# A change to a kernel

A Trainium2 kernel in Tile for eight cores. Each change is traced through the code before it is run; then its result is given, and at the end why.

## The inputs

From the reference program:

~~~python
D_MODEL = 1024
BATCH = 1
SEQ = 1024
DEPTH = 1
GRID_W = 64
CTX_LEN = 256
MIX_W = D_MODEL
GDN_W = MIX_W // 2
GDN_DK = 128
GDN_DV = 128
GDN_HEADS = GDN_W // GDN_DV
SSM_W = MIX_W - GDN_W
SSM_HEADDIM = 64
SSM_HEADS = SSM_W // SSM_HEADDIM
SSM_GROUPS = 2
SSM_STATE = 128
SHORT_CONV = 3
CHUNK = 64
D_FF = ((8 * D_MODEL // 3 + 127) // 128) * 128
FFN_CONV = 3
EPS = 1e-6
GDN_SPLITS = (GDN_HEADS * GDN_DK, GDN_HEADS * GDN_DK, GDN_HEADS * GDN_DV, GDN_W, 2 * GDN_HEADS, 2 * GDN_HEADS)
SSM_SPLITS = (SSM_W, SSM_W, SSM_GROUPS * SSM_STATE, SSM_GROUPS * SSM_STATE, 2 * SSM_HEADS)
IN_DIM = sum(GDN_SPLITS) + sum(SSM_SPLITS)
GDN_CONV_CH = 2 * GDN_HEADS * GDN_DK + GDN_HEADS * GDN_DV
SSM_CONV_CH = SSM_W + 2 * SSM_GROUPS * SSM_STATE
kernel_name = 'hybrid_gdn_ssd_convglu_dit'
~~~

The reference program's inputs, by name, type and shape, before any split over the cores:

~~~text
x: bfloat16 [1, 1024, 1024]
c: bfloat16 [1, 1024]
ctx: bfloat16 [1, 256, 1024]
c_ctx: bfloat16 [1024]
w_ada: bfloat16 [1, 1024, 6144]
b_ada: bfloat16 [1, 6144]
norm1_g: bfloat16 [1, 1024]
w_in: bfloat16 [1, 1024, 3616]
gdn_conv_w: bfloat16 [1, 3, 1536]
gdn_A_log: bfloat16 [1, 2, 4]
gdn_dt_bias: bfloat16 [1, 2, 4]
gdn_norm_g: bfloat16 [1, 128]
ssm_conv_w: bfloat16 [1, 3, 1024]
ssm_conv_b: bfloat16 [1, 1024]
ssm_A_log: bfloat16 [1, 2, 8]
ssm_dt_bias: bfloat16 [1, 2, 8]
ssm_D: bfloat16 [1, 8]
ssm_norm_g: bfloat16 [1, 512]
w_out: bfloat16 [1, 1024, 1024]
norm2_g: bfloat16 [1, 1024]
ffn_w_gate: bfloat16 [1, 1024, 2816]
ffn_w_up: bfloat16 [1, 1024, 2816]
ffn_conv_w: bfloat16 [1, 3, 3, 2816]
ffn_conv_b: bfloat16 [1, 2816]
ffn_w_down: bfloat16 [1, 2816, 1024]
final_norm_g: bfloat16 [1024]
~~~

## The kernel

This version passes the check below. Parts that the changes do not touch are left out, as marked.

~~~python
import numpy as np
import ml_dtypes
import concourse.bass as bass
from concourse import mybir
from concourse.replica_groups import get_cc_xor_peer_info
BF = mybir.dt.bfloat16
F32 = mybir.dt.float32
AF = mybir.ActivationFunctionType
OP = mybir.AluOpType
GROUPS = [list(range(8))]
EPS = 1e-6
FT = (128, 128, 96)
# ... lines 13 to 22 left out
def _tables():
# ... lines 24 to 38 left out
    cb = np.concatenate(cols, axis=1).astype(ml_dtypes.bfloat16)
# ... lines 40 to 44 left out
def kernel(tc, ins, outs):
    nc = tc.nc
    V, A, T, G, SY = nc.vector, nc.scalar, nc.tensor, nc.gpsimd, nc.sync
# ... lines 48 to 61 left out
    with ExitStack() as es:
        cp = es.enter_context(tc.tile_pool(name="cp", bufs=1))
        pp = es.enter_context(tc.tile_pool(name="pp", bufs=8, space=bass.MemoryType.PSUM))
        wp = es.enter_context(tc.tile_pool(name="wp", bufs=1))
        mid = ExitStack()
        mp = mid.enter_context(tc.tile_pool(name="mp", bufs=1))
        def ps(dt=F32):
            if dt == F32:
                return pp.tile([128, 512], F32, name="psf", tag="ps")
            return pp.tile([128, 1024], BF, name="psb", tag="ps")
        def ct(shape, dt, name):
            return cp.tile(shape, dt, name=name)
        def mm(o, l, r, start, stop):
            T.matmul(o, l, r, start=start, stop=stop, skip_group_check=True)
        cb = ct([128, cb_np.shape[1]], BF, "cb")
        I = cb[:, 0:128]
        J = cb[:, 128:256]
        LE = cb[:, 256:384]
        SU = cb[:, 384:512]
        ONES = cb[:, 512:640]
        NEG = cb[:, 640:1152]
        M1 = cb[:, 1152:1280]
        LM = [cb[:, 1280 + 64 * i:1344 + 64 * i] for i in range(6)]
        Pm = ct([128, 128], BF, "Pm")
        hm = ct([128, 2], F32, "hm")
# ... lines 87 to 93 stand in the diff
        cvs_t = mp.tile([128, 3880], BF, name="cvs_t")
        gsend = cvs_t[:, 0:40].rearrange("p (j f) -> p j f", j=2)
        cva = cvs_t[:, 40:3880].rearrange("p (c f) -> p c f", c=6)
        cvr = [mp.tile([128, 1960 - 40 * i], BF, name=f"cvr{i}") for i in range(2)]
        cvbs = [cvr[0][:, 40:1960].rearrange("p (c f) -> p c f", c=3), cvr[1][:].rearrange("p (c f) -> p c f", c=3)]
        small = ct([128, 10, 4], F32, "small")
        xown = ct([128, 1024], BF, "xown")
        recv_t = ct([128, 8, 256], BF, "recv_t")
        gz = ct([128, 1024], BF, "gz")
        g1r = ct([128, 1024], BF, "g1r")
        g2r = ct([128, 1024], BF, "g2r")
        fgr = ct([128, 1024], BF, "fgr")
        nh = ct([128, 16], F32, "nh")
        nA = ct([128, 3], F32, "nA")
        V.memset(nh[:], -0.5)
        wg = wp.tile([128, 8, 352], BF, name="wg")
        wu = wp.tile([128, 8, 352], BF, name="wu")
        wo = wp.tile([128, 8, 1024], BF, name="wo")
        def span(n):
            if n == 0:
                return 0, slice(0, 128)
            if n == 1:
                return 1, slice(512, 640)
            if n < 6:
                return 0, slice((n - 1) * 128, n * 128)
            return 1, slice((n - 6) * 128, (n - 5) * 128)
        def gate(t, src=None):
            src = mods[:, 0, 0:1] if src is None else src
            V.tensor_copy(out=t, in_=src[0:t.shape[0]])
        def to_partner(c_, dst, src, sem):
            for arm in tc.SwitchCoreId([mybir.EngineType.Pool], n=128):
                peer = get_cc_xor_peer_info(arm.logical, 1)
                c_.remote_dma(dst, src, remote_sem=sem, pid=peer.peer_pid, routing_id=peer.peer_routing_id, dma_engine_mask=peer.peer_dma_mask)
                c_.wait_inc(sem, bin(peer.peer_dma_mask).count("1"), acquire=[dst])
        def rsq(o, ss, n, scale):
            V.tensor_scalar(out=o, in0=ss, scalar1=scale, scalar2=EPS, op0=OP.mult, op1=OP.add)
            G.tensor_tensor(out=o, in0=o, in1=nh[0:o.shape[0], 0:n], op=OP.pow)
        pzs = ExitStack()
# ... lines 132 to 137 stand in the diff
            junk = pa.tile([128, 1024], BF, name="junk")
            junkv = pa.tile([128, 1024], BF, name="junkv")
            rc = pa.tile([22, 128], BF, name="rc")
            rowsa = pa.tile([21, 128], BF, name="rowsa")
            rowsb = pa.tile([21, 128], BF, name="rowsb")
            xhl = pa.tile([2, 1024], BF, name="xhl")
            hx = pa.tile([128, 8, 642], BF, name="hx")
            win = pa.tile([128, 8, 6, 128], BF, name="win")
            wblk = pa.tile([128, 8, 32], BF, name="wblk")
            gc = cp.tile([128, 56], BF, name="gc")
            warm = pa.tile([128, 1], F32, name="warm")
            V.memset(warm[:], 0.0)
            A.activation(warm[:], warm[:], AF.Silu)
            SY.dma_start(out=rc[0:8, :], in_=ins["c"][0, :].rearrange("(a b) -> a b", b=128))
            A.dma_start(out=cb[:, 0:256], in_=cb_d[:, 0:256])
            SY.dma_start(out=rc[8:16, :], in_=ins["c_ctx"][:].rearrange("(a b) -> a b", b=128))
            SY.dma_start(out=rc[16:22, :], in_=ins["b_ada"][0, :].rearrange("(a b) -> a b", b=128))
# ... lines 155 to 183 left out
            SY.dma_start(out=rowsb[18:19, :], in_=scb[:, bass.ds(h * 128, 128)])
            SY.dma_start(out=rowsb[19:21, :], in_=scb[:, 512:1024].rearrange("a (g c) -> (a g) c", g=2)[:, bass.ds(gq * 128, 128)])
            ccol = pa.tile([128, 16], BF, name="ccol")
            bcol = pa.tile([128, 6], F32, name="bcol")
            pt = ps(BF)
            T.transpose(pt[:, 0:22], rc[:, :], cb[0:22, 0:22])
            A.activation(ccol[:], pt[:, 0:16], AF.Silu)
            V.tensor_copy(out=bcol[:], in_=pt[:, 16:22])
            cc = ccol[:].rearrange("p (s k) -> p s k", s=2)
            pmod = ps()
            for m in range(6):
                for k in range(8):
                    mm(pmod[:, 2 * m:2 * m + 2], wada[:, k, m * 128:(m + 1) * 128], cc[:, :, k], k == 0, k == 7)
            mine = pa.tile([128, 6, 2], F32, name="mine")
            V.tensor_tensor(out=mine[:], in0=pmod[:, 0:12].rearrange("p (m c) -> p m c", c=2),
                            in1=bcol[:].unsqueeze(2).to_broadcast([128, 6, 2]), op=OP.add)
            with tc.collective(replica_groups=GROUPS, shared_outs=[mods[:]], sems=1) as c_:
# ... lines 201 to 206 stand in the diff
            SY.dma_start(out=cb[:, 256:], in_=cb_d[:, 256:])
            SY.dma_start(out=hm[:], in_=hm_d[:])
            SY.dma_start(out=xown[:], in_=ins["x"][0, bass.ds(pid * 128, 128), :])
# ... lines 210 to 217 stand in the diff
            ev = [0]
            def scale_in(o, i, sc, bi, on_act):
                if on_act:
                    A.activation(o, i, AF.Identity, bias=bi, scale=sc)
                else:
                    V.tensor_scalar(out=o, in0=i, scalar1=sc, scalar2=bi, op0=OP.mult, op1=OP.add)
            def sumsq(i, o, on_act):
                P = i.shape[0]
                if on_act:
                    A.activation(junk[0:P, :], i, AF.Square, accum_out=o)
                else:
                    V.scalar_tensor_tensor(out=junkv[0:P, :], in0=i, scalar=1.0, in1=i, op0=OP.mult, op1=OP.mult, accum_out=o)
# ... lines 230 to 238 left out
            pt = ps(BF)
# ... lines 240 to 276 left out
            pt = ps(BF)
            T.transpose(pt[:, 0:21], rowsb[:, :], cb[0:21, 0:21])
            V.tensor_copy(out=tcol[:], in_=pt[:, 0:21])
            dg = pa.tile([128, 18, 128], BF, name="dg")
            for g in (1, 0, 2, 3, 4, 5):
                for k in range(3):
                    V.tensor_scalar(out=dg[:, k * 6 + g, :], in0=I, scalar1=tcol[:, k * 6 + g:k * 6 + g + 1], scalar2=None, op0=OP.mult)
            V.scalar_tensor_tensor(out=AB[:, 4, :], in0=mod[:, 32:40, 0], scalar=1.0, in1=cols[:, 8:16], op0=OP.add, op1=OP.mult)
            V.tensor_copy(out=AB[:, 5, :], in_=mod[:, 24:32, 0])
            FULL = [(0, 321), (321, 642)]
            XONLY = [(129, 386), (386, 642)]
            us = {}
            def project(c):
# ... lines 290 to 296 stand in the diff
                        mm(pj[:, 0:b - a], win[:, k, c, :], hx[:, k, a:b], k == 0, k == 7)
                    m = min(max(a, 129), b)
                    if m > a:
                        V.tensor_copy(out=u[:, a + 1:m + 1], in_=pj[:, 0:m - a])
                    V.tensor_copy(out=u[:, m + 2:b + 2], in_=pj[:, m - a:b - a])
            def conv1(c):
                u = us[c]
                g = (1, 0, 2, 3, 4, 5)[c]
                for u0, L, t0 in ((0, 128, 0), (130, 512, 128)):
# ... lines 306 to 308 left out
                    for k in range(3):
                        mm(pj[:, 0:L], dg[:, k * 6 + g, :], u[:, u0 + k:u0 + k + L], k == 0, k == 2)
                    if c < 3:
                        A.activation(cva[:, c, t0:t0 + L], pj[:, 0:L], AF.Silu)
# ... lines 313 to 316 left out
            with tc.collective(replica_groups=GROUPS, shared_outs=[t[:] for t in cvr], sems=2, alternate_barrier_sems=True) as c_:
                def gates():
# ... lines 319 to 329 left out
                    V.tensor_tensor(out=z6[:], in0=pv[:, :, 0:6], in1=ga6[:, 1, :].unsqueeze(1).to_broadcast([128, 5, 6]), op=OP.add)
                    V.scalar_tensor_tensor(out=ab6[:], in0=z6[:], scalar=-1.0, in1=z6[:], op0=OP.mult, op1=OP.min)
                    A.activation(be2[:], pv[:, :, 6:8], AF.Exp, scale=-1.0)
                    A.activation(ab6[:], ab6[:], AF.Exp)
                    A.activation(nA[:], ga6[:, 0, 0:3], AF.Exp)
                    A.activation(ab6[:], ab6[:], AF.Ln, bias=1.0)
                    V.tensor_scalar(out=be2[:], in0=be2[:], scalar1=1.0, scalar2=None, op0=OP.add)
                    V.reciprocal(be2[:], be2[:])
                    V.scalar_tensor_tensor(out=sp6[:], in0=z6[:], scalar=0.0, in1=ab6[:], op0=OP.max, op1=OP.add)
# ... lines 339 to 341 left out
                    V.tensor_copy(out=sms[:, 4:0:-1, 3:4], in_=be2[:, 1:5, 1:2])
                    smv = sms[:].rearrange("p s c -> p (s c)")
                    V.tensor_copy(out=gsend[:, 0], in_=smv)
                    V.tensor_tensor(out=gsend[:, 1], in0=smv, in1=gsend[:, 0], op=OP.subtract)
                    V.tensor_copy(out=small[:, 0, 0:3], in_=sp6[:, 0, 0:3])
# ... lines 347 to 355 stand in the diff
                        conv1(c - 1)
# ... lines 357 to 391 stand in the diff
        send = mp.tile([128, 8, 256], BF, name="send")
        zr = pz.tile([128, 1024], BF, name="zr")
        with tc.tile_pool(name="pm", bufs=1) as pm:
            def mt(shape, dt, name):
                return pm.tile(shape, dt, name=name)
            kqx = [mt([128, 2, 640], BF, f"kq{i}") for i in range(2)]
# ... lines 398 to 406 stand in the diff
            V.tensor_copy(out=cvb[:, 0, :], in_=cvx(1, 2)[:, ::-1])
            def kqs(a, n):
                w, tk = span(n)
                return kqx[w][:, a, tk]
            def cvs(c, n):
# ... lines 412 to 419 left out
            for (w, a, t0, L) in jobs:
                sq = pm.tile([128, 512], BF, name="sq", tag="sq", bufs=2)
                src = cvx(w, a)[:, t0:t0 + L]
                V.tensor_tensor(out=sq[:, 0:L], in0=src, in1=src, op=OP.mult)
                pn = ps()
                mm(pn[:, 0:L], ONES, sq[:, 0:L], True, True)
                if w == 0:
                    rn = kqx[0][:, a, t0:t0 + L]
                else:
                    rn = pm.tile([128, 512], BF, name="rn", bufs=3)
                A.activation(rn[:, 0:L], pn[:, 0:L], AF.Ln, bias=epsc[:, 0:1])
                pns.append(rn)
            sp = small[:, :, 0:3]
# ... lines 433 to 455 stand in the diff
            V.tensor_tensor(out=bex[:], in0=be, in1=ec[:, 0, :, 0], op=OP.mult)
            for (w, a, t0, L), rn in zip(jobs, pns):
                A.activation(rn[:, 0:L], rn[:, 0:L], AF.Exp, scale=-0.5, bias=epsc[:, 1:2] if a else 0.0)
                o = kqx[w][:, a, 640 - t0 - L:640 - t0][:, ::-1] if w else kqx[w][:, a, t0:t0 + L]
                V.tensor_tensor(out=o, in0=cvx(w, a)[:, t0:t0 + L], in1=rn[:, 0:L], op=OP.mult)
            G.tensor_copy(out=cvb[:, 1, :], in_=cvx(1, 3)[:, ::-1])
            A.copy(cvb[:, 2, :], cvx(1, 4)[:, ::-1])
            dec = mt([128, 10, 4, 128], BF, "dec")
            er = mt([128, 8, 3, 128], BF, "er")
            rhs = mt([128, 10, 2, 128], BF, "rhs")
            kd = mt([128, 10, 128], BF, "kd")
            xdt = mt([128, 10, 128], BF, "xdt")
            xde = mt([128, 10, 128], BF, "xde")
            Bt = mt([128, 10, 128], BF, "Bt")
            Am = mt([128, 10, 128], BF, "Am")
            qkd = mt([128, 8, 128], BF, "qkd")
            cbd = mt([128, 8, 2, 128], BF, "cbd")
            qd = mt([128, 8, 128], BF, "qd")
            cd = mt([128, 8, 2, 128], BF, "cd")
            Tm = mt([128, 10, 128], BF, "Tm")
            Um = mt([128, 10, 128], BF, "Um")
            uw = mt([128, 10, 2, 128], BF, "uw")
            MT = mt([128, 10, 128], BF, "MT")
            Bn = mt([128, 10, 128], F32, "Bn")
            PT = mt([128, 8, 128], BF, "PT")
            def decay(n):
                pd = ps()
                if n < 2:
# ... lines 484 to 500 stand in the diff
                pv = pt[:, 0:512].rearrange("p (c f) -> p c f", c=4)
                for c, src in enumerate((kqs(0, n), cvs(2, n), cvs(3, n), cvs(4, n))):
                    T.transpose(pv[:, c, :], src, I)
                V.tensor_scalar(out=rhs[:, n, 0, :], in0=pv[:, 1, :], scalar1=be[:, n:n + 1], scalar2=None, op0=OP.mult)
                A.mul(rhs[:, n, 1, :], pv[:, 0, :], bex[:, n:n + 1])
                A.mul(kd[:, n, :], pv[:, 0, :], ec[:, 1, n, 0:1])
                V.tensor_tensor(out=xdt[:, n, :].rearrange("p (c f) -> p c f", c=2), in0=pv[:, 2, :].rearrange("p (c f) -> p c f", c=2),
                                in1=sp[:, n, 1:3].unsqueeze(2).to_broadcast([128, 2, 64]), op=OP.mult)
                G.tensor_tensor(out=xde[:, n, :].rearrange("p (c f) -> p c f", c=2), in0=xdt[:, n, :].rearrange("p (c f) -> p c f", c=2),
                                in1=ec[:, 1, n, 1:3].unsqueeze(2).to_broadcast([128, 2, 64]), op=OP.mult)
                A.copy(Bt[:, n, :], pv[:, 3, :])
            def scores(n):
                w, tk = span(n)
                pk = ps()
                if n < 2:
                    mm(pk[:, 0:128], kqs(0, n), kqs(0, n), True, True)
                else:
                    mm(pk[:, 0:256], kqs(0, n), kqx[w][:, :, tk], True, True)
                    mm(pk[:, 256:384], cvs(4, n), cvs(5, n), True, True)
                V.scalar_tensor_tensor(out=Am[:, n, :], in0=pk[:, 0:128], scalar=be[:, n:n + 1], in1=dec[:, n, 3, :], op0=OP.mult, op1=OP.mult)
                if n >= 2:
                    m = n - 2
                    V.tensor_tensor(out=qkd[:, m, :], in0=pk[:, 128:256], in1=dec[:, n, 0, :], op=OP.mult)
                    V.tensor_tensor(out=cbd[:, m], in0=pk[:, 256:384].unsqueeze(1).to_broadcast([128, 2, 128]), in1=dec[:, n, 1:3, :], op=OP.mult)
                    G.tensor_tensor(out=qd[:, m, :], in0=kqs(1, n), in1=er[:, m, 0, :], op=OP.mult)
                    G.tensor_tensor(out=cd[:, m], in0=cvs(5, n).unsqueeze(1).to_broadcast([128, 2, 128]), in1=er[:, m, 1:3, :], op=OP.mult)
            def half(ap, b, which):
                return ap.rearrange("p n (k two b) -> p n k two b", two=2, b=b)[:, :, :, which, :]
            def inv_base(sl):
                t1 = pm.tile([128, 5, 128], BF, name="t1", tag="sq", bufs=2)
                V.tensor_tensor(out=t1[:], in0=Am[:, sl, :], in1=M1.unsqueeze(1).to_broadcast([128, 5, 128]), op=OP.mult)
                V.tensor_tensor(out=Tm[:, sl, :], in0=I.unsqueeze(1).to_broadcast([128, 5, 128]), in1=t1[:], op=OP.subtract)
                pt = ps(BF)
# ... lines 534 to 540 stand in the diff
                    p = ps()
                    return p[:, 0:320].rearrange("p (n k b) -> p n k b", n=5, b=b)
                pz_ = bank()
                for i in range(5):
# ... lines 545 to 550 stand in the diff
                for i in range(5):
                    n = sl.start + i
                    mm(pu[:, i], Tm[:, n, :], half(Z[:, i:i + 1, :], b, 1)[:, 0], False, True)
                if b < 64:
                    pq = bank()
# ... lines 556 to 561 stand in the diff
                    V.tensor_tensor(out=tv, in0=tv, in1=pq, op=OP.add)
            def solve(n):
                pu = ps()
                mm(pu[:, 0:256], Um[:, n, :], rhs[:, n].rearrange("p c f -> p (c f)"), True, True)
                A.copy(uw[:, n].rearrange("p c f -> p (c f)"), pu[:, 0:256])
            def transition(n):
                pw = ps()
                mm(pw[:, 0:128], uw[:, n, 1, :], kd[:, n, :], True, True)
                mm(pw[:, 128:256], kd[:, n, :], uw[:, n, 0, :], True, True)
                if n >= 2:
                    mm(pw[:, 256:384], uw[:, n, 1, :], qkd[:, n - 2, :], True, True)
                V.tensor_scalar(out=MT[:, n, :], in0=pw[:, 0:128], scalar1=-1.0, scalar2=None, op0=OP.mult)
                A.copy(Bn[:, n, :], pw[:, 128:256])
                if n >= 2:
                    V.tensor_tensor(out=PT[:, n - 2, :], in0=qd[:, n - 2, :], in1=pw[:, 256:384], op=OP.subtract)
            Sf = [mt([128, 128], F32, f"Sf{i}") for i in range(2)]
# ... lines 578 to 581 left out
            def hstep(n):
                pH = ps()
                mm(pH[:, 0:128], Bt[:, n, :], xde[:, n, :], True, True)
                a, bq = Hf[n % 2], Hf[(n + 1) % 2]
                if n == 0:
                    V.tensor_copy(out=bq[:], in_=pH[:, 0:128])
                else:
                    for c in range(2):
                        cs = slice(c * 64, (c + 1) * 64)
                        V.scalar_tensor_tensor(out=bq[:, cs], in0=a[:, cs], scalar=ec[:, 2, n, 1 + c:2 + c], in1=pH[:, cs], op0=OP.mult, op1=OP.add)
                G.tensor_copy(out=Hb[n + 1][:], in_=bq[:])
# ... lines 593 to 618 left out
            def own_gate():
                V.tensor_tensor(out=dd[:], in0=gc[:, bass.ds(48 + h * 2, 2)], in1=hm[:], op=OP.mult)
                V.tensor_tensor(out=dd[:, 0:1], in0=dd[:, 0:1], in1=dd[:, 1:2], op=OP.add)
                V.tensor_scalar(out=dD[:], in0=I, scalar1=dd[:, 0:1], scalar2=None, op0=OP.mult)
                hxo = pz.tile([128, 8, 128], BF, name="hxo")
                xso = zr
                so = pz.tile([128, 2], F32, name="so")
                A.activation(xso[:], xown[:], AF.Square, accum_out=so[:, 0:1])
                rsq(so[:, 1:2], so[:, 0:1], 1, 1.0 / 1024)
                V.tensor_scalar(out=xso[:], in0=xown[:], scalar1=so[:, 1:2], scalar2=None, op0=OP.mult)
                pt = ps(BF)
                for k in range(8):
                    T.transpose(pt[:, k * 128:(k + 1) * 128], xso[:, k * 128:(k + 1) * 128], I)
                for k in range(8):
                    A.activation(hxo[:, k, :], pt[:, k * 128:(k + 1) * 128], AF.Identity, bias=AB[:, 1, k:k + 1], scale=AB[:, 0, k:k + 1])
                for hf in range(2):
                    pz_ = ps()
                    for k in range(8):
                        mm(pz_[:], hxo[:, k, :], wz[hf][:, k, :], k == 0, k == 7)
                    A.copy(zr[:, hf * 512:(hf + 1) * 512], pz_[:])
            g0, g1 = slice(0, 5), slice(5, 10)
            for n in range(5):
                decay(n)
                tokens(n)
# ... lines 643 to 667 stand in the diff
                    output(n - 3)
            for n in range(5, 10):
                transition(n)
            for n in range(5, 10):
# ... lines 672 to 675 left out
        with tc.collective(replica_groups=GROUPS, shared_outs=[recv_t[:]], sems=1) as c_:
            (rv,) = c_.sems
            inc = c_.remote_dma_broadcast_einops(recv_t[:], send[:], remote_sem=rv, rearrange="R p S f -> S p R f")
            c_.wait_inc(rv, inc, acquire=[recv_t[:]])
        A.activation(gz[:], zr[:], AF.Silu)
        pzs.close()
        mid.close()
        wdp = es.enter_context(tc.tile_pool(name="wdp", bufs=1))
        wd = [wdp.tile([128, 8, 1024], BF, name=f"wd{i}") for i in range(3)]
        with tc.tile_pool(name="pf", bufs=1) as pf:
            def ft(shape, dt, name, bufs=1):
                return pf.tile(shape, dt, name=name, bufs=bufs)
# ... lines 688 to 694 left out
            jk = ft([128, 1024], BF, "jk")
# ... lines 696 to 703 left out
            mix = ft([128, 1024], BF, "mix")
            og = ft([128, 512], F32, "og")
            V.tensor_tensor(out=og[:], in0=po[:], in1=gz[:, 0:512], op=OP.mult)
            V.tensor_tensor(out=mix[:, 0:512].rearrange("p (k f) -> p k f", k=4), in0=og[:].rearrange("p (k f) -> p k f", k=4),
                            in1=st[:, 0:4].unsqueeze(2).to_broadcast([128, 4, 128]), op=OP.mult)
            V.tensor_scalar(out=mix[:, 512:1024], in0=yg[:], scalar1=st[:, 4:5], scalar2=None, op0=OP.mult)
            pt = ps(BF)
            for k in range(8):
                T.transpose(pt[:, k * 128:(k + 1) * 128], mix[:, k * 128:(k + 1) * 128], I)
            mixT = ft([128, 8, 128], BF, "mixT")
            V.tensor_scalar(out=mixT[:, 0:4, :].rearrange("p k f -> p (k f)"), in0=pt[:, 0:512], scalar1=cols[:, 16:17], scalar2=None, op0=OP.mult)
            V.tensor_tensor(out=mixT[:, 4:8, :], in0=pt[:, 512:1024].rearrange("p (k f) -> p k f", k=4),
                            in1=cols[:, 17:21].unsqueeze(2).to_broadcast([128, 4, 128]), op=OP.mult)
            x1 = ft([128, 1024], F32, "x1")
            x1n = ft([128, 1024], BF, "x1n")
            s2 = ft([128, 4], F32, "s2")
# ... lines 720 to 738 stand in the diff
            for f in range(3):
                G.memset(gp[f][:], 0.0)
# ... lines 741 to 806 stand in the diff
                for r in range(8):
                    for hf in range(2):
                        mm(pw[hf][:], arecv[f][0:P, r, :], wd[f][0:P, r, hf * 512:(hf + 1) * 512], f == 0 and r == 0, f == 2 and r == 7)
            fin = [ft([128, 8, 256], BF, f"fin{i}") for i in range(4)]
            xo = ft([128, 1024], BF, "xo")
            with tc.collective(replica_groups=GROUPS, shared_outs=[t[:] for t in fin], sems=4) as c_:
                for hf in range(2):
                    hs = slice(hf * 512, (hf + 1) * 512)
                    V.tensor_tensor(out=og[:], in0=pw[hf][:], in1=g2r[:, hs], op=OP.mult)
                    V.tensor_tensor(out=x1[:, hs], in0=og[:], in1=x1[:, hs], op=OP.add)
                    A.activation(jk[:, hs], x1[:, hs], AF.Square, accum_out=s2[:, 2 + hf:3 + hf])
                V.tensor_tensor(out=s2[:, 2:3], in0=s2[:, 2:3], in1=s2[:, 3:4], op=OP.add)
                rsq(s2[:, 3:4], s2[:, 2:3], 1, 1.0 / 1024)
                for i in range(4):
                    cs = slice(i * 256, (i + 1) * 256)
                    V.scalar_tensor_tensor(out=xo[:, cs], in0=x1[:, cs], scalar=s2[:, 3:4], in1=fgr[:, cs], op0=OP.mult, op1=OP.mult)
                    inc = c_.remote_dma_broadcast_einops(fin[i][:], xo[:, cs], remote_sem=c_.sems[i], repeat="R p f -> S p R f")
                    c_.wait_inc(c_.sems[i], inc, acquire=[fin[i][:]])
# ... lines 825 to 828 left out
~~~

## The check

Each version is built for the chip and then run in the instruction-level simulator with its race detector on. The run must end, and the outputs must be finite and agree with the reference within bounds. A version can fail by a data race, a semaphore race, a deadlock, NaN or inf, wrong values, a read of memory that it has not written, or a refusal by the build. The simulator fills memory that was never written with NaN and refuses most reads of bytes that still belong to an earlier tile. Tile gives a tile its slot at its first write; tiles of one tag take their slots in the order in which the code first writes them, while other ready work may be reordered; a deadlock over slots is found when the kernel is built.

## Change 1, to the kernel above

~~~diff
--- before.py
+++ after.py
@@ -87,7 +87,7 @@
         cols = ct([128, 21], F32, "cols")
         tcol = ct([128, 21], F32, "tcol")
         fw = ct([128, 3, 10], F32, "fw")
-        d9 = ct([128, 27, 128], BF, "d9")
+        d9 = ct([128, 9, 128], BF, "d9")
         mods = ct([128, 8, 12], F32, "mods")
         mod = mods[:].rearrange("p r (m c) -> p (r m) c", c=2)
         AB = ct([128, 6, 8], F32, "AB")
@@ -132,6 +132,7 @@
         pz = pzs.enter_context(tc.tile_pool(name="pz", bufs=1))
         wz = [pz.tile([128, 8, 512], BF, name=f"wz{i}") for i in range(2)]
         rowsf = pz.tile([10, 352], BF, name="rowsf")
+        Zt = [pz.tile([128, 5, 128], BF, name=f"Zt{i}") for i in range(6)]
         with tc.tile_pool(name="pa", bufs=1) as pa:
             wada = pa.tile([128, 8, 768], BF, name="wada")
             xin = pa.tile([128, 5, 1024], BF, name="xin")
@@ -201,6 +202,8 @@
                 (recv,) = c_.sems
                 inc = c_.remote_dma_broadcast_einops(mods[:], mine[:].rearrange("p m c -> p (m c)"), remote_sem=recv, repeat="R p f -> S p R f")
                 c_.wait_inc(recv, inc, acquire=[mods[:]])
+            SY.dma_start(out=rowsf[0:9, :], in_=ins["ffn_conv_w"][0].rearrange("a b f -> (a b) f"))
+            SY.dma_start(out=rowsf[9:10, :], in_=ins["ffn_conv_b"][:, :])
             for i in range(2, 6):
                 gate(win[:, 0, i, 0:1], mine[:, 0, 0:1])
                 SY.dma_start(out=win[:, :, i, :], in_=wsrc[:, :, bass.ds(c0s[i], 128)])
@@ -210,8 +213,8 @@
             for i, z0 in enumerate((1536, 2064)):
                 gate(wz[i][:, 0, 0:1], mine[:, 0, 0:1])
                 SY.dma_start(out=wz[i][:], in_=wsrc[:, :, z0:z0 + 512])
-            SY.dma_start(out=rowsf[0:9, :], in_=ins["ffn_conv_w"][0].rearrange("a b f -> (a b) f"))
-            SY.dma_start(out=rowsf[9:10, :], in_=ins["ffn_conv_b"][:, :])
+            gate(wo[:, 0, 0:1])
+            SY.dma_start(out=wo[:], in_=ins["w_out"][0].rearrange("(k p) c -> p k c", p=128))
             ss = pa.tile([128, 5], F32, name="ss")
             rs = pa.tile([128, 5], F32, name="rs")
             sh = pa.tile([2, 2], F32, name="sh")
@@ -290,7 +293,7 @@
                 u = pa.tile([128, 644], BF, name="u", bufs=3)
                 us[c] = u
                 for c0 in (0, 130, 643):
-                    G.memset(u[:, c0:c0 + 1], 0.0)
+                    V.memset(u[:, c0:c0 + 1], 0.0)
                 for a, b in (XONLY if c in (1, 5) else FULL):
                     pj = ps()
                     for k in range(8):
@@ -347,9 +350,34 @@
                     V.tensor_copy(out=small[:, 2:6, 0:3], in_=sp6[:, 1:5, 0:3])
                     V.tensor_copy(out=small[:, 0, 3:4], in_=be2[:, 0, 0:1])
                     V.tensor_copy(out=small[:, 2:6, 3:4], in_=be2[:, 1:5, 0:1])
+                def tables(c):
+                    if c < 2:
+                        dst, m0 = ((g1r, 16), (g2r, 40))[c]
+                        dgm = pa.tile([128, 8, 128], BF, name="dgm", bufs=2)
+                        for k in range(8):
+                            V.tensor_scalar(out=dgm[:, k, :], in0=I, scalar1=mod[:, m0 + k, 0:1], scalar2=None, op0=OP.mult)
+                        for hf in range(2):
+                            pb = ps()
+                            mm(pb[:], ONES, dgm[:, 4 * hf:4 * hf + 4, :], True, True)
+                            A.copy(dst[:, hf * 512:(hf + 1) * 512], pb[:])
+                        if c == 0:
+                            for i in range(6):
+                                G.memset(Zt[i][:], 0.0)
+                            for k in range(8):
+                                G.tensor_tensor(out=wo[:, k, :], in0=wo[:, k, :], in1=g1r[:], op=OP.mult)
+                        else:
+                            pt = ps(BF)
+                            for f, P in enumerate(FT):
+                                T.transpose(pt[0:P, f * 10:f * 10 + 10], rowsf[:, f * 128:f * 128 + P], cb[0:10, 0:10])
+                            for f, P in enumerate(FT):
+                                V.tensor_copy(out=fw[0:P, f, :], in_=pt[0:P, f * 10:f * 10 + 10])
+                    elif c == 3:
+                        for t in range(9):
+                            V.tensor_scalar(out=d9[0:96, t, 0:96], in0=cb[0:96, 0:96], scalar1=fw[0:96, 2, t:t + 1], scalar2=None, op0=OP.mult)
                 for c in range(7):
                     if c < 6:
                         project(c)
+                    tables(c)
                     if c == 0:
                         gates()
                     if c > 0:
@@ -357,35 +385,15 @@
                     if c in (3, 6):
                         i = c // 3 - 1
                         to_partner(c_, cvr[i][:], cvs_t[:, 1960 * i:1960 + 1920 * i], c_.sems[i])
-            def tail_tables():
-                pt = ps(BF)
-                for f, P in enumerate(FT):
-                    T.transpose(pt[0:P, f * 10:f * 10 + 10], rowsf[:, f * 128:f * 128 + P], cb[0:10, 0:10])
-                for f, P in enumerate(FT):
-                    V.tensor_copy(out=fw[0:P, f, :], in_=pt[0:P, f * 10:f * 10 + 10])
-                for f, P in enumerate(FT):
-                    for t in range(9):
-                        V.tensor_scalar(out=d9[0:P, f * 9 + t, 0:P], in0=cb[0:P, 0:P], scalar1=fw[0:P, f, t:t + 1], scalar2=None, op0=OP.mult)
-                for (dst, m0) in ((g1r, 16), (g2r, 40)):
-                    dgm = pa.tile([128, 8, 128], BF, name="dgm", bufs=2)
-                    for k in range(8):
-                        V.tensor_scalar(out=dgm[:, k, :], in0=I, scalar1=mod[:, m0 + k, 0:1], scalar2=None, op0=OP.mult)
-                    for hf in range(2):
-                        pb = ps()
-                        mm(pb[:], ONES, dgm[:, 4 * hf:4 * hf + 4, :], True, True)
-                        A.copy(dst[:, hf * 512:(hf + 1) * 512], pb[:])
-            tail_tables()
             psm = ps()
             for j in range(2):
                 mm(psm[:, 0:20], J, cvr[0][:, 20 * j:20 * j + 20], j == 0, j == 1)
             V.tensor_copy(out=small[:, 1, :], in_=psm[:, 0:4])
             V.tensor_copy(out=small[:, 6:10, :].rearrange("p n c -> p (n c)"), in_=psm[:, 4:20])
-            gate(wo[:, 0, 0:1])
             gate(wg[:, 0, 0:1])
             gate(wu[:, 0, 0:1])
             gate(fgr[:, 0:1])
             SY.dma_start(out=fgr[:], in_=ins["final_norm_g"][:].partition_broadcast(128))
-            SY.dma_start(out=wo[:], in_=ins["w_out"][0].rearrange("(k p) c -> p k c", p=128))
             SY.dma_start(out=wg[:], in_=ins["ffn_w_gate"][0].rearrange("(k p) c -> p k c", p=128))
             SY.dma_start(out=wu[:], in_=ins["ffn_w_up"][0].rearrange("(k p) c -> p k c", p=128))
             dump("small", small[:])
@@ -398,9 +406,6 @@
             epsc = mt([128, 2], F32, "epsc")
             V.memset(epsc[:, 0:1], EPS)
             V.memset(epsc[:, 1:2], float(np.log(128.0 ** -0.5)))
-            Zt = [mt([128, 5, 128], BF, f"Zt{i}") for i in range(6)]
-            for i in range(6):
-                G.memset(Zt[i][:], 0.0)
             def cvx(w, c):
                 return cva[:, c] if w == 0 else cvbs[c // 3][:, c % 3]
             cvb = mt([128, 3, 640], BF, "cvb")
@@ -433,23 +438,18 @@
             be = small[:, :, 3]
             g3 = mt([128, 10, 3], F32, "g3")
             V.scalar_tensor_tensor(out=g3[:], in0=sp, scalar=-1.0, in1=nA[:].unsqueeze(1).to_broadcast([128, 10, 3]), op0=OP.mult, op1=OP.mult)
-            ghl = mt([128, 2, 10, 3], BF, "ghl")
-            V.tensor_copy(out=ghl[:, 0], in_=g3[:])
-            V.tensor_tensor(out=ghl[:, 1], in0=g3[:], in1=ghl[:, 0], op=OP.subtract)
+            gb = mt([128, 10, 3], BF, "gb")
+            V.tensor_copy(out=gb[:], in_=g3[:])
             pcol = ps()
             for i, m in enumerate((LE, SU, ONES)):
-                for j in range(2):
-                    mm(pcol[:, i * 30:(i + 1) * 30], m, ghl[:, j].rearrange("p n c -> p (n c)"), j == 0, j == 1)
-            X = mt([128, 2, 10, 3, 128], BF, "X")
-            for j in range(2):
-                eng = V
-                eng.tensor_tensor(out=X[:, j, 0:2, 0, :], in0=LE.unsqueeze(1).to_broadcast([128, 2, 128]),
-                                  in1=ghl[:, j, 0:2, 0:1].to_broadcast([128, 2, 128]), op=OP.mult)
-                for s in (2, 6):
-                    eng = G if j and s == 6 else V
-                    eng.tensor_tensor(out=X[:, j, s:s + 4].rearrange("p n c i -> p (n c) i"),
-                                      in0=LE.unsqueeze(1).to_broadcast([128, 12, 128]),
-                                      in1=ghl[:, j, s:s + 4].rearrange("p n c -> p (n c)").unsqueeze(2).to_broadcast([128, 12, 128]), op=OP.mult)
+                mm(pcol[:, i * 30:(i + 1) * 30], m, gb[:].rearrange("p n c -> p (n c)"), True, True)
+            X = mt([128, 10, 3, 128], BF, "X")
+            V.tensor_tensor(out=X[:, 0:2, 0, :], in0=LE.unsqueeze(1).to_broadcast([128, 2, 128]),
+                            in1=gb[:, 0:2, 0:1].to_broadcast([128, 2, 128]), op=OP.mult)
+            for eng, a, b in ((V, 2, 6), (G, 6, 10)):
+                eng.tensor_tensor(out=X[:, a:b].rearrange("p n c i -> p (n c) i"),
+                                  in0=LE.unsqueeze(1).to_broadcast([128, 12, 128]),
+                                  in1=gb[:, a:b].rearrange("p n c -> p (n c)").unsqueeze(2).to_broadcast([128, 12, 128]), op=OP.mult)
             ec = mt([128, 3, 10, 3], F32, "ec")
             A.activation(ec[:].rearrange("p a n c -> p (a n c)"), pcol[:, 0:90], AF.Exp)
             bex = mt([128, 10], F32, "bex")
@@ -484,17 +484,14 @@
                     mm(pd[:, 384:512], I, NEG[:, 384:512], True, False)
                 else:
                     mm(pd[:], I, NEG, True, False)
-                    for j in range(2):
-                        mm(pd[:, 0:384], SU, X[:, j, n].rearrange("p c i -> p (c i)"), False, False)
-                for j in range(2):
-                    mm(pd[:, 384:512], X[:, j, n, 0, :], SU, False, j == 1)
+                    mm(pd[:, 0:384], SU, X[:, n].rearrange("p c i -> p (c i)"), False, False)
+                mm(pd[:, 384:512], X[:, n, 0, :], SU, False, True)
                 if n < 2:
                     A.activation(dec[:, n, 3, :], pd[:, 384:512], AF.Exp)
                 else:
                     A.activation(dec[:, n].rearrange("p c i -> p (c i)"), pd[:], AF.Exp)
                     pr = ps()
-                    for j in range(2):
-                        mm(pr[:, 0:384], ONES, X[:, j, n].rearrange("p c i -> p (c i)"), j == 0, j == 1)
+                    mm(pr[:, 0:384], ONES, X[:, n].rearrange("p c i -> p (c i)"), True, True)
                     A.activation(er[:, n - 2].rearrange("p c i -> p (c i)"), pr[:, 0:384], AF.Exp)
             def tokens(n):
                 pt = ps(BF)
@@ -534,7 +531,7 @@
                 for i in range(5):
                     T.transpose(pt[:, i * 128:(i + 1) * 128], Tm[:, sl.start + i, :], I)
                 A.copy(Um[:, sl, :].rearrange("p n f -> p (n f)"), pt[:, 0:640])
-            def inv_level(sl, li):
+            def inv_level(sl, li, fill=()):
                 b = 2 << li
                 kb = 64 // b
                 def bank():
@@ -545,6 +542,8 @@
                     n = sl.start + i
                     mm(pz_[:, i], Am[:, n, :], half(Um[:, n:n + 1, :], b, 1)[:, 0], True, True)
                 Z = Zt[li]
+                if fill:
+                    fill[0]()
                 V.tensor_tensor(out=half(Z[:], b, 1), in0=pz_, in1=LM[li].rearrange("p (k b) -> p k b", b=b).unsqueeze(1).to_broadcast([128, 5, kb, b]), op=OP.mult)
                 pu = bank()
                 mm(pu, I, half(Um[:, sl, :], b, 1), True, False)
@@ -556,6 +555,8 @@
                     for i in range(5):
                         n = sl.start + i
                         mm(pq[:, i], Z[:, i, :], half(Tm[:, n:n + 1, :], b, 0)[:, 0], True, True)
+                if len(fill) > 1:
+                    fill[1]()
                 A.copy(half(Um[:, sl, :], b, 1), pu)
                 if b < 64:
                     tv = half(Tm[:, sl, :], b, 0)
@@ -643,25 +644,22 @@
                 scores(n)
             inv_base(g0)
             for n in range(5, 10):
-                inv_level(g0, n - 5)
-                decay(n)
-                tokens(n)
+                inv_level(g0, n - 5, (lambda: decay(n), lambda: tokens(n)))
                 scores(n)
-            inv_level(g0, 5)
-            inv_base(g1)
             for n in range(3):
                 hstep(n)
-            for i in range(6):
-                inv_level(g1, i)
+            inv_level(g0, 5, (lambda: inv_base(g1), own_gate))
+            def post_a(i):
                 if i < 5:
                     solve(i)
+                if i + 3 < 9:
+                    hstep(i + 3)
+            def post_b(i):
                 if i > 0:
                     transition(i - 1)
                     sstep(i - 1)
-                if i + 3 < 9:
-                    hstep(i + 3)
-                if i == 0:
-                    own_gate()
+            for i in range(6):
+                inv_level(g1, i, (lambda: post_a(i), lambda: post_b(i)))
             for n in range(5, 10):
                 solve(n)
                 if n < 8:
@@ -720,19 +718,19 @@
             pw = [ps(), ps()]
             for hf in range(2):
                 hs = slice(hf * 512, (hf + 1) * 512)
+                mm(pw[hf][:], I, xown[:, hs], True, False)
                 for k in range(8):
-                    mm(pw[hf][:], mixT[:, k, :], wo[:, k, hs], k == 0, k == 7)
-                V.tensor_tensor(out=x1[:, hs], in0=pw[hf][:], in1=g1r[:, hs], op=OP.mult)
-                V.tensor_tensor(out=x1[:, hs], in0=x1[:, hs], in1=xown[:, hs], op=OP.add)
-            A.activation(jk[:], x1[:], AF.Square, accum_out=s2[:, 0:1])
+                    mm(pw[hf][:], mixT[:, k, :], wo[:, k, hs], False, k == 7)
+                A.activation(jk[:, hs], pw[hf][:], AF.Square, accum_out=s2[:, 2 * hf:2 * hf + 1])
+            V.tensor_tensor(out=s2[:, 0:1], in0=s2[:, 0:1], in1=s2[:, 2:3], op=OP.add)
             rsq(s2[:, 1:2], s2[:, 0:1], 1, 1.0 / 1024)
-            V.tensor_scalar(out=x1n[:], in0=x1[:], scalar1=s2[:, 1:2], scalar2=None, op0=OP.mult)
+            V.tensor_scalar(out=x1n[:, 0:512], in0=pw[0][:], scalar1=s2[:, 1:2], scalar2=None, op0=OP.mult)
+            A.mul(x1n[:, 512:1024], pw[1][:], s2[:, 1:2])
             pt = ps(BF)
             for k in range(8):
                 T.transpose(pt[:, k * 128:(k + 1) * 128], x1n[:, k * 128:(k + 1) * 128], I)
             h2 = ft([128, 8, 128], BF, "h2")
-            t2 = ft([128, 8, 128], BF, "t2")
-            h2a = [ft([128, 8, 4, 128], BF, f"h2a{i}") for i in range(2)]
+            h2a = [ft([128, 8, 2, 128], BF, f"h2a{i}") for i in range(4)]
             gp = [ft([128, 18, 66], BF, f"gp{i}") for i in range(3)]
             asend = [ft([128, 8, 128], BF, f"asend{i}") for i in range(3)]
             arecv = [ft([128, 8, 128], BF, f"arecv{i}") for i in range(3)]
@@ -741,66 +739,86 @@
             G.memset(asend[2][96:128], 0.0)
             dump("mix", mix[:])
             dump("x1", x1[:])
-            with tc.collective(replica_groups=GROUPS, shared_outs=[h2a[0][:], h2a[1][:]], sems=2) as c_:
-                for i in range(2):
-                    ks = slice(4 * i, 4 * i + 4)
-                    V.tensor_tensor(out=t2[:, ks], in0=pt[:, i * 512:(i + 1) * 512].rearrange("p (k f) -> p k f", k=4),
-                                    in1=AB[:, 4, ks].unsqueeze(2).to_broadcast([128, 4, 128]), op=OP.mult)
-                    V.tensor_tensor(out=h2[:, ks], in0=t2[:, ks], in1=AB[:, 5, ks].unsqueeze(2).to_broadcast([128, 4, 128]), op=OP.add)
-                    inc = c_.remote_dma_broadcast_einops(h2a[i][:].rearrange("p r k f -> p r (k f)"), h2[:, ks].rearrange("p k f -> p (k f)"),
+            with tc.collective(replica_groups=GROUPS, shared_outs=[t[:] for t in h2a], sems=4) as c_:
+                for i in range(4):
+                    for k in (2 * i, 2 * i + 1):
+                        src = pt[:, k * 128:(k + 1) * 128]
+                        if k % 2:
+                            A.activation(h2[:, k, :], src, AF.Identity, bias=AB[:, 5, k:k + 1], scale=AB[:, 4, k:k + 1])
+                        else:
+                            V.tensor_scalar(out=h2[:, k, :], in0=src, scalar1=AB[:, 4, k:k + 1], scalar2=AB[:, 5, k:k + 1], op0=OP.mult, op1=OP.add)
+                    inc = c_.remote_dma_broadcast_einops(h2a[i][:].rearrange("p r k f -> p r (k f)"), h2[:, 2 * i:2 * i + 2].rearrange("p k f -> p (k f)"),
                                                          remote_sem=c_.sems[i], repeat="R p f -> S p R f")
                     c_.wait_inc(c_.sems[i], inc, acquire=[h2a[i][:]])
+            for hf in range(2):
+                V.tensor_copy(out=x1[:, hf * 512:(hf + 1) * 512], in_=pw[hf][:])
             wdv = ins["ffn_w_down"][0].rearrange("(r q) c -> q r c", q=352)
             for f, P in enumerate(FT):
-                V.tensor_copy(out=wd[f][:, 0, 0:1], in_=h2a[1][:, 0, 0, 0:1])
+                V.tensor_copy(out=wd[f][:, 0, 0:1], in_=h2a[3][:, 0, 0, 0:1])
                 SY.dma_start(out=wd[f][0:P], in_=wdv[f * 128:f * 128 + P])
             def proj(f, P, w, banks, k0, k1):
                 for k in range(k0, k1):
                     for hf in range(2):
                         mm(banks[hf][0:P, :].rearrange("p (r f) -> p r f", r=4), w[:, k, f * 128:f * 128 + P],
-                           h2a[k // 4][:, 4 * hf:4 * hf + 4, k % 4, :], k == 0, k == 7)
+                           h2a[k // 2][:, 4 * hf:4 * hf + 4, k % 2, :], k == 0, k == 7)
             def gate_out(f, P, banks):
                 for hf in range(2):
                     o = gp[f][0:P, 1 + 8 * hf:9 + 8 * hf, 1:65]
                     i = banks[hf][0:P, :].rearrange("p (r c) -> p r c", r=8)
-                    if hf:
-                        V.tensor_copy(out=o, in_=i)
-                    else:
-                        A.copy(o, i)
-            def conv(f, P, ubanks):
+                    A.copy(o, i)
+            ups = [ft([128, 2, 512], BF, f"ups{i}") for i in range(3)]
+            def up_out(f, P, banks):
+                for hf in range(2):
+                    A.copy(ups[f][0:P, hf, :], banks[hf][0:P, :])
+            def glu(f, P, hf, src):
+                sa = ft([128, 512], BF, "sa", bufs=2)
+                A.activation(sa[0:P], src, AF.Silu, bias=fw[0:P, f, 9:10])
+                V.tensor_tensor(out=asend[f][0:P, 4 * hf:4 * hf + 4, :].rearrange("p r f -> p (r f)"), in0=sa[0:P], in1=ups[f][0:P, hf, :], op=OP.mult)
+            def conv_pe(f, P):
                 for hf in range(2):
                     pc = ps()
                     for t in range(9):
                         dr, dc = t // 3, t % 3
-                        mm(pc[0:P, :].rearrange("p (r c) -> p r c", r=8), d9[0:P, f * 9 + t, 0:P],
+                        mm(pc[0:P, :].rearrange("p (r c) -> p r c", r=8), d9[0:P, t, 0:P],
                            gp[f][0:P, dr + 8 * hf:dr + 8 * hf + 8, dc:dc + 64], t == 0, t == 8)
-                    sa = ft([128, 512], BF, "sa", bufs=2)
-                    A.activation(sa[0:P], pc[0:P, :], AF.Silu, bias=fw[0:P, f, 9:10])
-                    V.tensor_tensor(out=asend[f][0:P, 4 * hf:4 * hf + 4, :].rearrange("p r f -> p (r f)"), in0=sa[0:P], in1=ubanks[hf][0:P, :], op=OP.mult)
+                    glu(f, P, hf, pc[0:P, :])
+            def conv_dve(f, P):
+                acc = ft([128, 16, 64], F32, "acc", bufs=2)
+                for t in range(9):
+                    dr, dc = t // 3, t % 3
+                    src = gp[f][0:P, dr:dr + 16, dc:dc + 64]
+                    if t == 0:
+                        V.tensor_scalar(out=acc[0:P], in0=src, scalar1=fw[0:P, f, 0:1], scalar2=None, op0=OP.mult)
+                    else:
+                        V.scalar_tensor_tensor(out=acc[0:P], in0=src, scalar=fw[0:P, f, t:t + 1], in1=acc[0:P], op0=OP.mult, op1=OP.add)
+                for hf in range(2):
+                    glu(f, P, hf, acc[0:P, 8 * hf:8 * hf + 8, :].rearrange("p r c -> p (r c)"))
             with tc.collective(replica_groups=GROUPS, shared_outs=[a[:] for a in arecv], sems=3) as c_:
                 def exchange(f):
                     inc = c_.remote_dma_broadcast_einops(arecv[f][:], asend[f][:], remote_sem=c_.sems[f], rearrange="R p S f -> S p R f")
                     c_.wait_inc(c_.sems[f], inc, acquire=[arecv[f][:]])
                 pg, pu = [ps(), ps()], [ps(), ps()]
-                for k0 in (0, 4):
-                    proj(0, 128, wg, pg, k0, k0 + 4)
-                    proj(0, 128, wu, pu, k0, k0 + 4)
+                for k0 in range(0, 8, 2):
+                    proj(0, 128, wg, pg, k0, k0 + 2)
+                    proj(0, 128, wu, pu, k0, k0 + 2)
                 gate_out(0, 128, pg)
-                pg = [ps(), ps()]
+                up_out(0, 128, pu)
+                conv_dve(0, 128)
+                exchange(0)
+                pg, pu = [ps(), ps()], [ps(), ps()]
                 proj(1, 128, wg, pg, 0, 8)
                 gate_out(1, 128, pg)
-                conv(0, 128, pu)
-                exchange(0)
-                pu = [ps(), ps()]
+                conv_dve(1, 128)
+                pg2 = [ps(), ps()]
+                proj(2, 96, wg, pg2, 0, 8)
+                gate_out(2, 96, pg2)
                 proj(1, 128, wu, pu, 0, 8)
-                pg = [ps(), ps()]
-                proj(2, 96, wg, pg, 0, 8)
-                gate_out(2, 96, pg)
-                conv(1, 128, pu)
+                up_out(1, 128, pu)
                 exchange(1)
                 pu = [ps(), ps()]
                 proj(2, 96, wu, pu, 0, 8)
-                conv(2, 96, pu)
+                up_out(2, 96, pu)
+                conv_pe(2, 96)
                 exchange(2)
             pw = [ps(), ps()]
             for f, P in enumerate(FT):
~~~

### Trace

1. The hunks, in diff order.
 - `d9` shrinks from 27 to 9 planes (cp).
 - `Zt`, six [128,5,128] BF tiles, moves from pool pm to pz.
 - The `rowsf` DMAs move up. The `wo` gate and DMA move up into pool pa's lifetime.
 - The `u` memsets move from G to V.
 - `tables(c)` replaces `tail_tables`. It touches `dgm`, `g1r`, `g2r`, `Zt`, `wo`, `fw`, `d9` and "ps" banks.
 - `ghl` (two halves) becomes `gb`, and `X` loses its leading 2. `pcol`, `decay` and `pr` follow.
 - `inv_level` gains `fill`, and the driver loops are reordered.
 - `x1` is formed in PSUM from `xown` and the scaled `wo`. The new sums go to `s2[:,0]` and `s2[:,2]`.
 - `h2a` becomes four tiles with four semaphores. `x1` is copied out later.
 - The FFN gains `ups`, `up_out`, `glu`, `conv_dve` and `conv_pe`, in a new order.

2. Space in the tail, where tiles are added. `ups` takes 3 x 2048 = 6144 bytes and `acc` takes 2 x 4096 = 8192. `t2` gives back 2048 and `d9` 4608, while `h2a` stays at 16384. The net is +7680 bytes. The printed tiles add up to about 21.5 kB in cp, 27648 in wp, 49152 in wd and 87000 in pf, about 185 kB together. The Trainium skill's SBUF page gives about 208 KiB usable. The left-out tiles in 688 to 703 would have to exceed 27 kB to matter. In the middle phase pz gains 7680, while pm loses 7680 for `Zt` and 7680 for `X`.

3. `tables`. Is each operand written before it is read?
 - Trip c=0 reads `mod`, filled by the first collective, and `ONES`, from `cb[:, 256:]`, loaded earlier. It writes `g1r` through two banks, then `wo[:, k, :]` times `g1r[:]` on G. All of those operands are BF in SBUF, so GpSimd may take them.
 - `wo` is written by `gate`, then by the DMA, then in place; Tile tracks that chain.
 - Trip c=1 transposes `rowsf` and fills `fw`.
 - Trip c=2 takes neither branch.
 - Trip c=3 reads `fw[0:96, 2, t:t+1]`, filled at c=1, and writes `d9[0:96, 0..8, 0:96]`.
 - Trips 4 to 6 do nothing.
 `conv_pe` reads `d9[0:P, t, 0:P]` with P=96 only, which matches the shrink.

4. `Zt` lifetime. The memsets run in trip c=0. `inv_level` writes only the odd half of each block and the PE reads the whole tile, so the zeros in the other half must survive. pz closes by `pzs.close()` after pm has ended, so the storage remains valid.

5. `gb`. Does dropping the low half break values? Each g keeps about eight significant bits. The same rounded g feeds `ec`, `dec` and `er`, so the decays stay mutually consistent. The groups close: for n>=2, `mm(pd[:], I, NEG, True, False)` starts, 384 columns accumulate, and the last 128 end with stop. An error of up to about 0.4% of an exponent of a few units is modest. The bound is not printed, so a small doubt remains.

6. Fills.
 - At n=5, `inv_level(g0, 0, ...)` writes `pz_`, calls `decay(5)`, reads `pz_`, fills `pu` and `pq`, then calls `tokens(5)`. At most about three banks are held beside a fill's own one or two.
 - The lambdas are called within the same trip, so n is right.
 - After n=9, `scores(9)` is done, so `inv_base(g1)` inside `inv_level(g0, 5, ...)` finds `Am[5:10]`.
 - For g1, i=0 runs solve(0) and hstep(3). i=3 runs solve(3), hstep(6), transition(2) and sstep(2). i=5 runs hstep(8), transition(4) and sstep(4). `Um` of g0 is final by then.
 `own_gate` holds `pu`, one `pt` and two banks, which fits eight.

7. Residual in PSUM. For each half, `mm(pw[hf][:], I, xown[:, hs], True, False)` starts the bank and the eight products follow with start False; the last has stop. Only one group is open per bank. `A.activation` squares into `s2[:,0]` and `s2[:,2]`, which are added. `A.mul` and `V.tensor_scalar` each read one PSUM operand, which is legal. `x1` is now written only after the h2a collective, yet `dump("x1", x1[:])` stands before it. The body of `dump` is left out, so nothing is concluded from that line.

8. `h2a`. For i=0 k is 0 and 1; for i=3 it is 6 and 7. Each send has its own `c_.sems[i]` and its own destination of 8 x 256. `proj` reads `h2a[k // 2]` at `k % 2`, so k=7 gives tile 3, plane 1. The A and V reads of one `pt` bank are serialized by Tile. This closes.

9. FFN, f=0. `proj(0,...)` fills `pg` and `pu`. Then `gate_out(0,128,pg)` and `up_out(0,128,pu)` write `gp[0]` and `ups[0]`. `conv_dve(0,128)` builds `acc` over nine taps of `gp[0][0:128, dr:dr+16, dc:dc+64]`, whose rows reach 18 and columns 66, inside the tile. It then calls `glu(0,128,hf,...)`, which reads `ups[0][0:P, hf, :]`. The writer precedes the reader. `exchange(0)` follows.

10. FFN, f=1. The issued order is `proj(1, 128, wg, pg, 0, 8)`, `gate_out(1, 128, pg)`, `conv_dve(1, 128)`, then the f=2 gate projection, then `proj(1, 128, wu, pu, 0, 8)`, `up_out(1, 128, pu)`, `exchange(1)`. Does `conv_dve(1, 128)` need `ups[1]`? Its last loop is `glu(f, P, hf, acc[0:P, ...])`, and `glu` ends in `V.tensor_tensor(out=asend[f]..., in0=sa[0:P], in1=ups[f][0:P, hf, :], op=OP.mult)`. So both hf=0 and hf=1 read `ups[1]` here. The only writer of `ups` is `up_out`, and for f=1 it is called later. `ft([128, 2, 512], BF, f"ups{i}")` only names the tile, and no memset covers it.

11. Could the scheduler move the write ahead of the read? Tile takes dependencies from the order in which instructions are traced, so the later write becomes a write after the read and is held behind it. The tile has no slot from a first write when the read is traced. The product therefore uses bytes that `up_out(1)` has not produced on any schedule.

12. FFN, f=2. `up_out(2, 96, pu)` precedes `conv_pe(2, 96)`, whose `glu` reads rows 0 to 95 of `ups[2]`. This is ordered. `asend[2][96:128]` is zeroed earlier. Bank order over the FFN runs pg, pu, pg, pg2, pu, pu, pc; each pair is released by an A copy or activation that waits on nothing later, so no slot cycle appears.

13. Weighing. The precision of `gb` and the unseen `dump` are possibilities. The read of `ups[1]` in `conv_dve(1, 128)` before `up_out(1, 128, pu)` is certain on every schedule. The forecast is a failure as a read of memory never written. NaN in the output is how it would show if the read were let through.

Verdict before the run: it reads memory that it has not written, or goes out of bounds (chance of passing: 3 in 100).

### Result

The version read memory that it had not written, or went out of bounds.

~~~text
concourse.bass_interp.WorkerFailure: Worker process crashed during simulation: 1 (exit code 1), 2 (exit code 1), 3 (exit code 1), 4 (exit code 1), 5 (exit code 1), 6 (exit code 1), 7 (exit code 1)
Worker 1 raised RuntimeError: Attempt to read data for sbuf tensor ups1_2363 (id: 170) accessed memory that's potentially conflicting with
- Am_1364 (line 404, id: 102)
- qkd_1365 (line 404, id: 103)
~~~

## Trying a fix

Step 10 found it: `ups1_2363` in the message is `ups[1]`, whose bytes still belong to the earlier tiles `Am_1364` and `qkd_1365`. `conv_dve(1, 128)` has to follow `up_out(1, 128, pu)`. `dump("x1", x1[:])`, noted in step 7, has the same slip and moves below the copies.

~~~diff
--- before.py
+++ after.py
@@ -739,5 +739,4 @@
             G.memset(asend[2][96:128], 0.0)
             dump("mix", mix[:])
-            dump("x1", x1[:])
             with tc.collective(replica_groups=GROUPS, shared_outs=[t[:] for t in h2a], sems=4) as c_:
                 for i in range(4):
@@ -753,4 +752,5 @@
             for hf in range(2):
                 V.tensor_copy(out=x1[:, hf * 512:(hf + 1) * 512], in_=pw[hf][:])
+            dump("x1", x1[:])
             wdv = ins["ffn_w_down"][0].rearrange("(r q) c -> q r c", q=352)
             for f, P in enumerate(FT):
@@ -809,5 +809,4 @@
                 proj(1, 128, wg, pg, 0, 8)
                 gate_out(1, 128, pg)
-                conv_dve(1, 128)
                 pg2 = [ps(), ps()]
                 proj(2, 96, wg, pg2, 0, 8)
@@ -815,4 +814,5 @@
                 proj(1, 128, wu, pu, 0, 8)
                 up_out(1, 128, pu)
+                conv_dve(1, 128)
                 exchange(1)
                 pu = [ps(), ps()]
~~~

Both halves of `ups[1]` are now written before `glu` reads them, and `exchange(1)` still follows the products. `conv_dve` takes no PSUM bank, and the tile sizes stay as they were, so neither count nor space changes. What remains is what the crash hid: the single-precision-half `gb`, the scaled `wo`, and the last exchanges. The rounding looks modest against a bound that is not printed, so passing is likely. Chance of passing: 87 in 100.

The patched version passed the check.

The pass confirms that the patch cures the fault (the patched version was not run on a chip). In the code it moves the taps of `conv_dve(1, 128)` behind the f=2 gate projection. Moving `proj(1, 128, wu, pu, 0, 8)` and `up_out(1, 128, pu)` above it should also serve by the same order of write and read, but that was not run. That `dump("x1", x1[:])` has "the same slip" is a guess at left-out lines. "single-precision-half `gb`" is false: `gb` is bfloat16.

## Why change 1 failed

The rule comes from the code and the message: a tile must be written before the first read that the code issues, because Tile orders accesses as they are traced. Before the change, `conv(1, 128, pu)` followed `proj(1, 128, wu, pu, 0, 8)`, so the product had its operand. A chip would be harmed too (not run): by the code, `exchange(1)` would send a product formed from stale bytes.

The trace in hindsight. The forecast was right: step 10 decided it, and step 11 holds that no schedule repairs it. Step 1 is false in "move up into pool pa's lifetime": the old `wo` gate and DMA, indented like the call `tail_tables()`, already stood inside that pool's block and only move earlier in it. Step 13 is false in naming NaN as the sign if the read were let through: the message places the bytes in tiles that earlier code had written, so stale values would enter the product. Step 2 leaned on left-out tiles, and step 7 left `dump` open. The patched version keeps `gb` and the tile sizes, so its pass settles the doubts of steps 2 and 5 for this check. It moves the `dump` of `x1`, so its pass says nothing of that line's old place.

To carry over. When a fused step is split so that an operand comes from a newly staged tile, check in each reordered call that the staging write is issued before the helper that reads it, including reads at the helper's end.
